# A change to a kernel

A Trainium2 kernel in Tile for eight cores. Each change is traced through the code before it is run; then its result is given, and at the end why.

## The inputs

From the reference program:

~~~python
D_MODEL = 2048
BATCH = 1
SEQ = 512
DEPTH = 1
D_MIX = D_MODEL
D_CONV = D_MIX // 2
CONV_WIDTH = 3
N_HEADS = 8
HEAD_DIM = 128
D_ATTN = N_HEADS * HEAD_DIM
N_KV_HEADS = 2
GQA_GROUP = N_HEADS // N_KV_HEADS
D_KV = N_KV_HEADS * HEAD_DIM
N_BRANCH = 3
CMP_LEN = 32
CMP_STRIDE = 16
CMP_HIDDEN = 256
SLC_LEN = 64
N_SLC = 16
WINDOW = 512
Q_BLOCK = 128
ROPE_THETA = 10000.0
D_FF = 4 * D_MODEL
EPS = 1e-6
FORCE_BONUS = 1e4
D_IN = 3 * D_CONV + D_ATTN + 2 * N_BRANCH * D_KV + N_BRANCH * N_HEADS
kernel_name = "hybrid_shortconv_nsa_adaln_block"
_drawn_inputs = setup_float32
def setup_float32(seed: int = 0) -> dict:
    key = jax.random.key(0)
    ks = jax.random.split(key, 24)
    f32 = jnp.float32
    def nrm(k, shape, s):
        return jax.random.normal(k, shape, f32) * s
    L = DEPTH
    return {
        "x": nrm(ks[0], (BATCH, SEQ, D_MODEL), 1.0),
        "c": nrm(ks[1], (BATCH, D_MODEL), 1.0),
        "w_ada": nrm(ks[2], (L, D_MODEL, 6 * D_MODEL), 0.5 * D_MODEL ** -0.5),
        "b_ada": nrm(ks[3], (L, 6 * D_MODEL), 0.02),
        "norm1_g": 1.0 + nrm(ks[4], (L, D_MODEL), 0.02),
        "w_in": nrm(ks[5], (L, D_MODEL, D_IN), D_MODEL ** -0.5),
        "conv_w": nrm(ks[6], (L, CONV_WIDTH, D_CONV), CONV_WIDTH ** -0.5),
        "conv_b": nrm(ks[7], (L, D_CONV), 0.02),
        "cmp_pe_k": nrm(ks[8], (L, CMP_LEN, HEAD_DIM), 0.1),
        "cmp_pe_v": nrm(ks[9], (L, CMP_LEN, HEAD_DIM), 0.1),
        "cmp_w1_k": nrm(ks[10], (L, CMP_LEN * HEAD_DIM, CMP_HIDDEN), (CMP_LEN * HEAD_DIM) ** -0.5),
        "cmp_w2_k": nrm(ks[11], (L, CMP_HIDDEN, HEAD_DIM), CMP_HIDDEN ** -0.5),
        "cmp_w1_v": nrm(ks[12], (L, CMP_LEN * HEAD_DIM, CMP_HIDDEN), (CMP_LEN * HEAD_DIM) ** -0.5),
        "cmp_w2_v": nrm(ks[13], (L, CMP_HIDDEN, HEAD_DIM), CMP_HIDDEN ** -0.5),
        "gnorm_conv_g": 1.0 + nrm(ks[14], (L, D_CONV), 0.02),
        "gnorm_attn_g": 1.0 + nrm(ks[15], (L, D_ATTN), 0.02),
        "w_out": nrm(ks[16], (L, D_MIX, D_MODEL), D_MIX ** -0.5),
        "norm2_g": 1.0 + nrm(ks[17], (L, D_MODEL), 0.02),
        "w_ff1": nrm(ks[18], (L, D_MODEL, D_FF), D_MODEL ** -0.5),
        "w_ff2": nrm(ks[19], (L, D_FF, D_MODEL), D_FF ** -0.5),
        "normf_g": 1.0 + nrm(ks[20], (D_MODEL,), 0.02),
    }
def setup_float32(seed=0):
    import zlib
    import numpy as np
    out = dict(_drawn_inputs(seed))
    spreads = {}
    factors = {'norm1_g': 7.133,
     'conv_b': 191.53,
     'cmp_pe_k': 8.0,
     'cmp_pe_v': 13.234,
     'gnorm_conv_g': 112.316,
     'gnorm_attn_g': 109.901,
     'norm2_g': 18.091,
     'normf_g': 24.011}
    for name, (base, spread) in spreads.items():
        noise = np.random.default_rng([zlib.crc32(name.encode()), seed]).standard_normal(out[name].shape)
        drawn = base * np.exp(spread * noise) if base else spread * noise
        out[name] = __import__('jax').numpy.asarray(drawn.astype(out[name].dtype))
    for name, factor in factors.items():
        out[name] = (out[name] * factor).astype(out[name].dtype)
    return out
def setup_inputs():
    return {k: jnp.asarray(v).astype(jnp.bfloat16) for k, v in setup_float32(0).items()}
~~~

## The kernel

This version passes the check below. Parts that the changes do not touch are left out, as marked.

~~~python
import numpy as np
import ml_dtypes
import concourse.bass as bass
from concourse import mybir
BF = mybir.dt.bfloat16
F32 = mybir.dt.float32
FP = mybir.dt.float16
ALU = mybir.AluOpType
ACT = mybir.ActivationFunctionType
AX = mybir.AxisListType
EPS = 1e-6
ALL = [list(range(8))]
EIGHT = ("core_a", "core_b", "hbm")
def input_shard_spec():
    return {
        "norm1_g": (None, EIGHT),
        "norm2_g": (None, EIGHT),
        "conv_w": (None, None, EIGHT),
        "conv_b": (None, EIGHT),
        "gnorm_conv_g": (None, EIGHT),
        "gnorm_attn_g": (None, EIGHT),
        "normf_g": (EIGHT,),
# ... lines 23 to 47 left out
def kernel(tc, ins, outs):
    nc = tc.nc
    V, S, G, P, SP = nc.vector, nc.scalar, nc.gpsimd, nc.tensor, nc.sync
    out = outs[0]
    ET = mybir.EngineType
# ... lines 53 to 65 left out
    def spd(after=None, **kw):
        d = SP.dma_start(**kw)
        prev = after or (last[-1] if last else None)
        if prev is not None:
            tc.add_manual_dep(
                d.ins, prev.ins.name,
                mybir.DependencyInfo(mybir.DependencyClass.NoSync, mybir.DependencyReason.SCHED_ONLY),
                reason="issue order",
            )
        last.append(d)
        return d
    def wload(o, i, depth=3):
        ins_ = spd(out=o, in_=i)
        if len(chain) >= depth:
            tc.add_manual_dep(
                ins_.ins,
                chain[-depth].ins.name,
                mybir.DependencyInfo(mybir.DependencyClass.Sync, mybir.DependencyReason.DATA),
                reason="dma depth",
            )
        chain.append(ins_)
        return ins_
    def hold(load, until):
        tc.add_manual_dep(
            load.ins, until.ins.name,
            mybir.DependencyInfo(mybir.DependencyClass.Sync, mybir.DependencyReason.DATA),
            reason="exchange first",
        )
    pending = []
    def fill(ns):
        t = 0
        while pending and t < ns:
            try:
                t += next(pending[0])
            except StopIteration:
                pending.pop(0)
    def drain(gen):
        if gen in pending:
            while pending[0] is not gen:
                fill(1)
            while pending and pending[0] is gen:
                fill(1)
# ... lines 108 to 111 left out
    ):
        def ps(tag, shape, dt=F32):
            n = {"mm": 2, "s": 3, "t": 2, "o": 1}[tag]
            return PS.tile(shape, dt, tag=tag, bufs=n, name="ps_" + tag)
        ident = K.tile([128, 128], BF, name="ident")
        idf = K.tile([128, 128], F32, name="idf")
        cc = K.tile([128, 2], F32, name="cc")
        mhalf = K.tile([128, 4], F32, name="mhalf")
        ones = K.tile([128, 1], BF, name="ones")
        wff1 = K.tile([128, 16, 1024], BF, name="wff1")
        vec = K.tile([128, 40], F32, name="vec")
        xo = K.tile([128, 4, 256], BF, name="xo")
        g12 = K.tile([128, 2, 256], BF, name="g12")
        nfB = K.tile([128, 256], F32, name="nfB")
        m2 = K.tile([128, 4], F32, name="m2")
        e1 = K.tile([128, 8, 4], F32, name="e1")
        hb = K.tile([128, 4 * 8 * 259], BF, name="hb")
        hT = hb[:, 0:8192].bitcast(FP).rearrange("p (k t) -> p k t", k=16)
        h2T = hb[:].rearrange("p (c r f) -> p c r f", c=4, r=8)
        h2p = [K.tile([128, 259], BF, name=f"h2p{c}") for c in range(4)]
        x1b = [K.tile([128, 256], BF, name=f"x1b{c}") for c in range(4)]
        g2c = K.tile([128, 2], FP, name="g2c")
        sc = K.tile([128, 16], FP, name="sc")
        jk2 = K.tile([128, 256], BF, name="jk2")
# ... lines 136 to 138 left out
            V.memset(h2p[c][:, 128:258:129], 0.0)
        def rsq(o, ss, scale, tmp, eng=V):
            eng.tensor_scalar(out=tmp, in0=ss, scalar1=scale, scalar2=EPS, op0=ALU.mult, op1=ALU.add)
            G.tensor_tensor(out=o, in0=tmp, in1=mhalf[:, 0 : o.shape[-1]], op=ALU.pow)
        with tc.sbuf_pool(name="early", bufs=1) as E, tc.sbuf_pool(name="wk", bufs=2) as W:
            tab = E.tile([128, 1280], FP, name="tab")
            msk = E.tile([128, 256], BF, name="msk")
            cosT, sinT = tab[:, 0:512], tab[:, 512:1024]
            rotM, identF = tab[:, 1024:1152], tab[:, 1152:1280]
            causal = msk[:, 0:128]
            cmpb = msk[:, 128:256].rearrange("p (c n) -> p c n", c=4)
            ycA = E.tile([128, 8, 516], BF, name="ycA")
            yaA = [E.tile([128, 8, 129], BF, name=f"yaA{c}") for c in range(4)]
            wgA = E.tile([128, 8, 48], BF, name="wgA")
            kvA = E.tile([128, 8, 512], FP, name="kvA")
            hidA = E.tile([128, 8, 62], F32, name="hidA")
            xnA = E.tile([128, 4, 8, 256], FP, tag="b16", bufs=2, name="xnA")
            ctx1 = tc.collective(
                replica_groups=ALL,
                shared_outs=[xnA[:], e1[:], wgA[:], kvA[:], hidA[:], ycA[:]]
                + [t[:] for t in yaA] + [hb[:]],
                sems=17,
            )
            cc1 = ctx1.__enter__()
            sem = list(cc1.sems)
            def ag(o, i, pat="R p f -> S p R f", a2a=False):
                s = sem.pop(0)
                kw = dict(rearrange=pat) if a2a else dict(repeat=pat)
                inc = cc1.remote_dma_broadcast_einops(o, i, remote_sem=s, **kw)
                cc1.wait_inc(s, inc, acquire=[o])
            crow = E.tile([16, 128], BF, name="crow")
            rows1 = E.tile([14, 128], BF, name="rows1")
            rowsP = E.tile([16, 128], BF, name="rowsP")
            rows3 = E.tile([10, 128], BF, name="rows3")
            ada1 = E.tile([128, 16, 2, 256], BF, tag="b16", bufs=2, name="ada")
            xs = E.tile([128, 2, 512], BF, name="xs")
            xnS = E.tile([128, 2, 512], FP, name="xnS")
            pairF = E.tile([128, 128], F32, name="pairF")
            asrc = ins["w_ada"][0, :, :].rearrange("(k p) (j m) -> p k j m", p=128, j=6)
            S.dma_start(out=tab[:], in_=d_tab[:, :])
            S.dma_start(out=ident[:], in_=d_msk[:, 256:384])
            S.dma_start(out=crow[:], in_=ins["c"][0, :].rearrange("(k p) -> k p", p=128))
            warm = E.tile([128, 4], F32, name="warm")
            S.activation(warm[:], mhalf[:], ACT.Tanh)
            S.dma_start(out=rows1[12:14, :], in_=ins["norm1_g"][0, :].rearrange("(k p) -> k p", p=128))
            bsrc = ins["b_ada"][0, :].rearrange("(j s h m) -> h s j m", j=6, s=8, h=2)
            for h in range(2):
                S.dma_start(out=rows1[6 * h : 6 * h + 6, :], in_=bsrc[h, bass.ds(pidA, 1), :, :])
            f1src = ins["w_ff1"][0, :, :].rearrange("(k p) n -> p k n", p=128)
            wff1_ = []
            def f1load(mp, depth, khs=(0, 1)):
                for kh in khs:
                    wff1_.append(wload(
                        wff1[:, 8 * kh : 8 * kh + 8, 256 * mp : 256 * mp + 256],
                        f1src[:, 8 * kh : 8 * kh + 8, 256 * mp : 256 * mp + 256],
                        depth=depth,
                    ))
            pidS = SP.partition_id()
            for h in range(2):
                spd(
                    out=xs[64 * h : 64 * h + 64, :, :],
                    in_=ins["x"][0, bass.ds(pidS * 64, 64), :].rearrange("t (q h c) -> h t q c", q=2, h=2)[h],
                )
            def ada_load(t, js):
                ls_ = []
                for kh in range(2):
                    for n, j in js:
                        w_ = wload(
                            t[:, 8 * kh : 8 * kh + 8, n, :],
                            asrc[:, 8 * kh : 8 * kh + 8, j, bass.ds(pidS * 256, 256)],
                        )
                        ls_.append(w_)
                return ls_
            ada_load(ada1, [(0, 0), (1, 1)])
            wgp = E.tile([128, 2, 24], BF, name="wgp")
            spd(
                out=wgp[:],
                in_=ins["w_in"][0, bass.ds(pidS * 256, 256), 5632:5656].rearrange("(h p) n -> p h n", p=128),
            )
            wsrc = ins["w_in"][0, :, :].rearrange("(k p) n -> p k n", p=128)
            wkv = E.tile([128, 16, 256], BF, tag="w8", bufs=2, name="wkv")
            fsel = pidS // 2 + pidS // 5 + pidS // 7
            wkv_ = []
            for kh in range(2):
                wkv_ += [None]
                wkv_[kh] = wload(wkv[:, 8 * kh : 8 * kh + 8, :], wsrc[:, 8 * kh : 8 * kh + 8, bass.ds(4096 + fsel * 256, 256)])
            spd(out=cc[:], in_=d_cc[bass.ds(pidS, 1), :, :].rearrange("o p f -> (o p) f"))
            wqc = [E.tile([128, 16, 128], BF, tag="wqc", bufs=4, name=f"wqc{n}") for n in range(4)]
            wq_ = wload(wqc[0][:], wsrc[:, :, bass.ds(3072 + pidS * 128, 128)])
            isk = (pidS // 2) % 2 == 0
            isv = (pidS // 2) % 2 == 1
            cond_a = {}
            def needs(inst, key):
                for d in cond_a[key]:
                    tc.add_manual_dep(
                        inst.ins, d.ins.name,
                        mybir.DependencyInfo(mybir.DependencyClass.Sync, mybir.DependencyReason.DATA),
                        reason="loaded under a condition",
                    )
            def either(key, out_, k_, v_):
                a_ = spd(out=out_, in_=k_, cond=isk)
                b_ = spd(after=last[-2], out=out_, in_=v_, cond=isv)
                cond_a.setdefault(key, []).append(a_)
                tc.declare_no_dep(b_.ins, a_.ins, reason="only one of the two runs")
            spd(out=msk[:], in_=d_msk[:, 0:256])
            either("pe", rowsP[:], ins["cmp_pe_k"][0, :, :], ins["cmp_pe_v"][0, :, :])
            cw1 = E.tile([128, 16, 256], BF, tag="w8", bufs=2, name="cw1")
            for kh in range(2):
                either(
                    "cw1",
                    cw1[:, 8 * kh : 8 * kh + 8, :],
                    *[
                        ins[nm][0, :, :].rearrange("(l p) n -> p l n", p=128)[:, 8 * kh : 8 * kh + 8, :]
                        for nm in ("cmp_w1_k", "cmp_w1_v")
                    ],
                )
            wb_ = []
            for n, off in ((1, 1024), (2, 2048)):
                for kh in range(2):
                    wb_.append(wload(
                        wqc[n][:, 8 * kh : 8 * kh + 8, :],
                        wsrc[:, 8 * kh : 8 * kh + 8, bass.ds(off + pidS * 128, 128)],
                    ))
            spd(out=rows3[0:2, :], in_=ins["norm2_g"][0, :].rearrange("(k p) -> k p", p=128))
            spd(out=rows3[2:5, :], in_=ins["conv_w"][0, :, :])
            spd(out=rows3[5:6, :], in_=ins["conv_b"][:, :])
            spd(out=rows3[6:7, :], in_=ins["gnorm_conv_g"][:, :])
            spd(out=rows3[7:8, :], in_=ins["gnorm_attn_g"][:, :])
            spd(out=rows3[8:10, :], in_=ins["normf_g"][:].rearrange("(k p) -> k p", p=128))
            for kh in range(2):
                wload(wqc[3][:, 8 * kh : 8 * kh + 8, :], wsrc[:, 8 * kh : 8 * kh + 8, bass.ds(pidS * 128, 128)])
            cw2 = E.tile([128, 2, 2, 128], BF, name="cw2")
            for n, nm in enumerate(("cmp_w2_k", "cmp_w2_v")):
                spd(out=cw2[:, n, :, :], in_=ins[nm][0, :, :].rearrange("(t p) n -> p t n", p=128))
            ada2 = E.tile([128, 16, 1, 256], BF, tag="b16", bufs=2, name="ada2")
            ada_load(ada2, [(0, 2)])
            wout = E.tile([128, 16, 256], BF, tag="w8", bufs=2, name="wout")
            wosrc = ins["w_out"][0, :, :].rearrange("(k p) n -> p k n", p=128)
            for kh in (1, 0):
                wload(wout[:, 8 * kh : 8 * kh + 8, :], wosrc[:, 8 * kh : 8 * kh + 8, :])
            spd(
                out=xo[:], in_=ins["x"][0, :, bass.ds(pidS * 256, 256)].rearrange("(c p) m -> p c m", p=128)
            )
            ada3 = E.tile([128, 16, 2, 256], BF, tag="b16", bufs=2, name="ada3")
            ada_load(ada3, [(0, 3), (1, 4)])
            f1load(0, 2)
            f1load(1, 4)
            f1load(2, 6)
            f1load(3, 6)
            def b_of(j):
                return vec[:, j : j + 7 : 6]
# ... lines 290 to 296 left out
                                pg[:, 2 * (n - ns[0]) + h, :],
                                lhsT=lhs(kt, n, h),
                                rhs=sc[:, kt : kt + 1].to_broadcast([128, w]),
                                start=(kt == 0 and n == ns[0] and h == 0),
                                stop=(kt == 15 and n == ns[-1] and h == 1),
                            )
                            yield 33
            def steps(g, n=1000):
                for _ in range(n):
                    if next(g, None) is None:
                        return
            jk = E.tile([128, 2, 512], BF, tag="jkz", name="jk")
            sab = E.tile([128, 2], F32, name="sab")
            rr = E.tile([128, 1], F32, name="rr")
            tmp1 = E.tile([128, 1], F32, name="tmp1")
            V.memset(pairF[:], 0.0)
            for a in range(2):
                for b in range(2):
                    V.tensor_copy(pairF[64 * a : 64 * a + 64, 64 * b : 64 * b + 64], ident[64 * a : 64 * a + 64, 64 * a : 64 * a + 64])
            def modulate(kt):
                R, h = kt // 2, kt % 2
                j = (kt % 4) * 64
                src = xnA[:, kt // 4, :, j : j + 64]
                dst = hT[:, kt, :].rearrange("p (r t) -> p r t", r=8)
                if kt % 4 == 3:
                    return S.activation(
                        dst, src, ACT.Identity, bias=e1[:, R, 2 + h : 3 + h], scale=e1[:, R, h : h + 1]
                    )
                else:
                    return V.tensor_scalar(
                        out=dst, in0=src, scalar1=e1[:, R, h : h + 1],
                        scalar2=e1[:, R, 2 + h : 3 + h], op0=ALU.mult, op1=ALU.add,
                    )
            pc = ps("t", [128, 16], BF)
            P.transpose(pc[:], crow[:], ident[0:16, 0:16])
            cT = E.tile([128, 16], F32, name="cT")
            V.tensor_copy(cT[:], pc[:])
            th = E.tile([128, 16], F32, name="th")
            S.activation(th[:], cT[:], ACT.Tanh, scale=0.5)
            V.tensor_scalar(out=th[:], in0=th[:], scalar1=0.5, scalar2=0.5, op0=ALU.mult, op1=ALU.add)
            V.tensor_tensor(out=sc[:], in0=th[:], in1=cT[:], op=ALU.mult)
            S.activation(jk[:, 0, :], xs[:, 0, :], ACT.Square, accum_out=sab[:, 0:1])
            V.scalar_tensor_tensor(
                out=jk[:, 1, :], in0=xs[:, 1, :], scalar=1.0, in1=xs[:, 1, :],
                op0=ALU.mult, op1=ALU.mult, accum_out=sab[:, 1:2],
            )
            pss = ps("t", [128, 1])
            for n in range(2):
                P.matmul(pss[:], lhsT=pairF[:], rhs=sab[:, n : n + 1], start=(n == 0), stop=(n == 1))
            rsq(rr[:], pss[:], 1.0 / 2048, tmp1[:])
            dg = E.tile([128, 128], FP, name="dg")
            V.tensor_scalar(out=dg[:], in0=ident[:], scalar1=rr[:], scalar2=None, op0=ALU.mult)
            for q in range(2):
                pt = ps("mm", [128, 4, 128])
                for k in range(4):
                    P.matmul(
                        pt[:, k, :], lhsT=xs[:, q, k * 128 : (k + 1) * 128], rhs=dg[:], start=True, stop=True
                    )
                cp = (S.copy, V.tensor_copy)[q](
                    xnS[:, q, :].rearrange("p (h k t) -> p k h t", h=2, k=4),
                    pt[:].rearrange("p k (h t) -> p k h t", h=2),
                )
                if q == 0:
                    hold(wkv_[0], cp)
            def xpiece(g):
                ag(xnA[:, g, :, :], xnS[:, g // 2, 256 * (g % 2) : 256 * (g % 2) + 256])
            xpiece(0)
            pv = ps("t", [128, 14], BF)
            P.transpose(pv[:], rows1[:], ident[0:14, 0:14])
            V.tensor_copy(vec[:, 0:14], pv[:])
            pg = ps("t", [128, 4, 1])
            e1p = E.tile([128, 4], F32, name="e1p")
            t1 = E.tile([128, 2], F32, name="t1")
            ge1 = gemv(ada1, pg)
            steps(ge1, 32)
            steps(ge1)
            V.tensor_tensor(out=e1p[:, 2:4], in0=pg[:, 0:2, 0], in1=b_of(0), op=ALU.add)
            V.tensor_tensor(out=t1[:], in0=pg[:, 2:4, 0], in1=b_of(1), op=ALU.add)
            e1done = V.scalar_tensor_tensor(
                out=e1p[:, 0:2], in0=t1[:], scalar=1.0, in1=vec[:, 12:14], op0=ALU.add, op1=ALU.mult
            )
            hold(wkv_[1], e1done)
            ag(e1[:], e1p[:])
            xpiece(1)
            V.tensor_copy(idf[:], ident[:])
            pwm = ps("o", [128, 512])
            for _ in range(7):
# ... lines 384 to 388 left out
            for kt in range(1, 16):
                md = modulate(kt)
                if kt == 2:
                    hold(wq_, md)
            ag(wgA[:], wgp[:].rearrange("p h n -> p (h n)"))
            ckv = E.tile([128, 512], FP, tag="c1", name="ckv")
            skv = E.tile([128, 512], FP, tag="c2", name="skv")
            V.tensor_scalar(out=ckv[:], in0=cosT, scalar1=cc[:, 0:1], scalar2=cc[:, 1:2], op0=ALU.mult, op1=ALU.add)
            V.tensor_scalar(out=skv[:], in0=sinT, scalar1=cc[:, 0:1], scalar2=None, op0=ALU.mult)
            def projg(w, pm, k0=0, k1=16):
                for kt in range(k0, k1):
                    P.matmul(pm[:], lhsT=w(kt), rhs=hT[:, kt, :], start=(kt == 0), stop=(kt == 15))
                    yield 263
            def rope1(pm, scale):
                u = W.tile([128, 512], FP, name="u")
                S.activation(u[:], pm[:], ACT.Copy, scale=scale)
                return u
            def rope2(u, co, si, dst):
                pr = ps("t", [128, 512])
                P.matmul(pr[:], lhsT=rotM, rhs=u[:], start=True, stop=True)
                a = W.tile([128, 512], FP, bufs=1, name="ra")
                b = W.tile([128, 512], FP, bufs=1, name="rb")
                V.tensor_tensor(out=a[:], in0=u[:], in1=co, op=ALU.mult)
                V.tensor_tensor(out=b[:], in0=pr[:], in1=si, op=ALU.mult)
                return V.tensor_tensor(out=dst, in0=a[:], in1=b[:], op=ALU.add)
            kvS = E.tile([128, 8, 512], FP, name="kvS")
            pm0 = ps("mm", [128, 512])
# ... lines 416 to 432 left out
            wg = E.tile([128, 16, 3], BF, name="wg")
            V.tensor_copy(wg[:], wgA[:].rearrange("p r (h n) -> p (r h) n", h=2)[:, :, bass.ds(pidV * 3, 3)])
            ag(kvA[:], kvS[:], "R p S f -> S p R f", a2a=True)
            steps(gq)
            uq = rope1(pmq, 128.0 ** -0.5)
            Gt = E.tile([128, 2, 2, 32], FP, name="Gt")
            G.memset(Gt[:], 0.0)
            kvc = E.tile([128, 3, 512], FP, name="kvc")
            V.memset(kvc[:, 2, :], 0.0)
            for g in range(2):
                kvdone = V.tensor_copy(kvc[:, g, 0:496], kvS[:, 4 * g, bass.ds((pidV % 2) * 16, 496)])
            hold(wb_[2], kvdone)
            pv2 = ps("t", [128, 16], BF)
            needs(P.transpose(pv2[:], rowsP[:], ident[0:16, 0:16]), "pe")
            V.tensor_copy(kvc[:, 2, 0:16], pv2[:])
            def vec2():
                pv3 = ps("t", [128, 10], BF)
                P.transpose(pv3[:], rows3[:], ident[0:10, 0:10])
                V.tensor_copy(vec[:, 14:24], pv3[:])
            pgt = ps("o", [128, 4, 3])
            for c in range(4):
                for kt in range(16):
                    P.matmul(
                        pgt[:, c, :], lhsT=hT[:, kt, c * 128 : (c + 1) * 128], rhs=wg[:, kt, :],
                        start=(kt == 0), stop=(kt == 15),
                    )
            qT = E.tile([128, 512], FP, name="qT")
            rope2(uq, cosT, sinT, qT[:])
            gate = E.tile([128, 4, 3], F32, name="gate")
            S.activation(gate[:], pgt[:], ACT.Tanh, scale=0.5)
            V.tensor_scalar(out=gate[:], in0=gate[:], scalar1=0.5, scalar2=0.5, op0=ALU.mult, op1=ALU.add)
            vm = E.tile([128, 1], F32, name="vm")
            V.tensor_scalar(out=vm[:], in0=cmpb[:, 0, 0:1], scalar1=0.0, scalar2=None, op0=ALU.is_ge)
            V.tensor_tensor(out=gate[:, 0, 0:1], in0=gate[:, 0, 0:1], in1=vm[:], op=ALU.mult)
            hidS = E.tile([128, 8, 62], F32, name="hidS")
            phs = []
            for t in range(2):
                ph = ps("s", [128, 93])
                for l in range(16):
                    mm = P.matmul(
                        ph[:].rearrange("p (g j) -> p g j", g=3),
                        lhsT=cw1[:, l, t * 128 : (t + 1) * 128], rhs=kvc[:, :, l : l + 481 : 16],
                        start=(l == 0), stop=(l == 15),
                    )
                    if t == 0 and l == 0:
                        needs(mm, "cw1")
                phs.append(ph)
                pec = E.tile([128, 1], F32, name=f"pec{t}")
                V.tensor_copy(pec[:], ph[:, 62:63])
                for g in range(2):
                    V.tensor_scalar(
                        out=hidS[:, 4 * g : 4 * g + 4, 31 * t : 31 * t + 31],
                        in0=ph[:, 31 * g : 31 * g + 31].unsqueeze(1).to_broadcast([128, 4, 31]),
                        scalar1=pec[:], scalar2=None, op0=ALU.add,
                    )
            ag(hidA[:], hidS[:], "R p S f -> S p R f", a2a=True)
            ycp = E.tile([128, 516], BF, name="ycp")
            cv = {}
            def conv():
                pm = ps("mm", [128, 512])
                yield from projg(lambda kt: wqc[1][:, kt, :], pm)
                cv["uc"] = E.tile([128, 512], BF, tag="c1", name="ucs")
                S.copy(cv["uc"][:], pm[:])
                pm = ps("mm", [128, 512])
                yield from projg(lambda kt: wqc[2][:, kt, :], pm)
                cv["h"] = pm
                pm = ps("mm", [128, 512])
                yield from projg(lambda kt: wqc[3][:, kt, :], pm)
                cv["b"] = pm
            def conv1():
                vpad = E.tile([128, 514], BF, tag="c2", name="vpad")
                G.memset(vpad[:, 0:2], 0.0)
                V.tensor_tensor(out=vpad[:, 2:514], in0=cv["h"][:], in1=cv["uc"][:], op=ALU.mult)
                z = E.tile([128, 512], F32, tag="jkz", name="z")
                S.activation(z[:], vpad[:, 2:514], ACT.Identity, bias=vec[:, 19:20], scale=vec[:, 18:19])
                cv["z"], cv["v"] = z, vpad
            def conv2():
                z, vpad = cv["z"], cv["v"]
                for k in (1, 0):
                    V.scalar_tensor_tensor(
                        out=z[:], in0=vpad[:, k : k + 512], scalar=vec[:, 16 + k : 17 + k], in1=z[:],
                        op0=ALU.mult, op1=ALU.add,
                    )
            def conv3():
                z = cv["z"]
                V.tensor_tensor(out=z[:], in0=cv["b"][:], in1=z[:], op=ALU.mult)
                ysq = E.tile([128, 512], BF, tag="c1", name="ysq")
                S.activation(ysq[:], z[:], ACT.Square)
                V.tensor_scalar(out=ycp[:, 0:512], in0=z[:], scalar1=vec[:, 20:21], scalar2=None, op0=ALU.mult)
                conv.ysq = ysq
            def conv_end():
                pq = ps("t", [128, 4])
                for c in range(4):
                    P.matmul(
                        pq[:, c : c + 1], lhsT=conv.ysq[:, c * 128 : (c + 1) * 128], rhs=ones[:],
                        start=True, stop=True,
                    )
                V.tensor_copy(ycp[:, 512:516], pq[:])
                ag(ycA[:], ycp[:])
            gcol = E.tile([128, 6], FP, name="gcol")
            def mod_g(n, tag):
                pg = ps(tag, [128, 2, 32])
                yield from gemv(ada2, pg, (n,))
                V.tensor_tensor(
                    out=gcol[:, 2 * n : 2 * n + 2], in0=pg[:, :, 0], in1=b_of(2 if n == 0 else 5), op=ALU.add
                )
            def bcast(n, dst, tag="t"):
                pb = ps(tag, [128, 256])
                for h in range(2):
                    P.matmul(
                        pb[:, h * 128 : (h + 1) * 128],
                        lhsT=gcol[:, 2 * n + h : 2 * n + h + 1].to_broadcast([128, 128]), rhs=identF,
                        start=True, stop=True,
                    )
                S.copy(dst, pb[:])
            def fold1(kh):
                V.tensor_tensor(
                    out=wout[:, 4 * kh : 4 * kh + 4, :], in0=wout[:, 4 * kh : 4 * kh + 4, :],
                    in1=g12[:, 0:1, :].to_broadcast([128, 4, 256]), op=ALU.mult,
                )
            def mod_n2():
                pg = ps("s", [128, 4, 32])
                yield from gemv(ada3, pg)
                V.tensor_tensor(out=m2[:, 2:4], in0=pg[:, 0:2, 0], in1=b_of(3), op=ALU.add)
                t2 = E.tile([128, 2], F32, name="t2")
                V.tensor_tensor(out=t2[:], in0=pg[:, 2:4, 0], in1=b_of(4), op=ALU.add)
                V.scalar_tensor_tensor(
                    out=m2[:, 0:2], in0=t2[:], scalar=1.0, in1=vec[:, 14:16], op0=ALU.add, op1=ALU.mult
                )
                S.copy(h2p[0][:, 128:258:129], m2[:, 2:4])
            g_conv, g_g1, g_n2 = conv(), mod_g(0, "o"), mod_n2()
            pending += [g_conv]
            kcT = E.tile([128, 32], FP, name="kcT")
            vcm = E.tile([32, 128], FP, name="vcm")
            def gelu():
                hx = E.tile([128, 2, 62], F32, name="hx")
                ha = E.tile([128, 2, 62], F32, name="ha")
                V.tensor_tensor(out=hx[:], in0=hidA[:, 0:4:2, :], in1=hidA[:, 1:4:2, :], op=ALU.add)
                V.tensor_tensor(out=ha[:], in0=hx[:], in1=hx[:], op=ALU.mult)
                V.scalar_tensor_tensor(
                    out=ha[:], in0=ha[:], scalar=1.0 / 0.044715, in1=hx[:], op0=ALU.add, op1=ALU.mult
                )
                S.activation(ha[:], ha[:], ACT.Tanh, scale=0.7978845608028654 * 0.044715)
                return hx, ha
            def gelu2(hx, ha):
                V.scalar_tensor_tensor(
                    out=Gt[:, :, :, 0:31], in0=ha[:].rearrange("p k (t j) -> p k t j", t=2), scalar=1.0,
                    in1=hx[:].rearrange("p k (t j) -> p k t j", t=2), op0=ALU.add, op1=ALU.mult,
                )
            def cmp2():
                pk = ps("s", [128, 2, 128])
                for t in range(2):
                    P.matmul(
                        pk[:, 0, 0:32], lhsT=cw2[:, 0, t, :], rhs=Gt[:, 0, t, :], start=(t == 0), stop=(t == 1)
                    )
                for t in range(2):
                    P.matmul(
                        pk[0:32, 1, :], lhsT=Gt[:, 1, t, :], rhs=cw2[:, 1, t, :], start=(t == 0), stop=(t == 1)
                    )
                S.activation(kcT[:], pk[:, 0, 0:32], ACT.Copy, scale=0.5)
                S.activation(vcm[:], pk[0:32, 1, :], ACT.Copy, scale=0.5)
            kT = {1: kvA[:, 4, :], 2: kvA[:, 6, :]}
            vN = {}
            for b, sl in ((1, 5), (2, 7)):
                vN[b] = E.tile([128, 4, 128], FP, name=f"vN{b}")
            def vtrans():
                for b, sl in ((1, 5), (2, 7)):
                    pt = ps("t", [128, 4, 128], FP)
                    for kb in range(4):
                        P.transpose(pt[:, kb, :], kvA[:, sl, kb * 128 : (kb + 1) * 128], identF)
                    S.copy(vN[b][:], pt[:])
            def busy(n):
                pw = ps("mm", [128, 512])
                for _ in range(n):
                    P.matmul(pw[:], lhsT=identF, rhs=tab[:, 0:512], start=True, stop=True)
            st = [dict() for _ in range(4)]
            ptc = E.tile([32, 4, 128], BF, name="ptc")
            def a_s(c):
                a_s1(c)
                a_s2(c)
            def a_s1(c):
# ... lines 614 to 616 left out
                d["nm"] = W.tile([128, 2], F32, name="nm")
                d["rs"] = W.tile([128, 2], F32, name="rs")
                d["p"], d["sp"] = {}, {}
                for b in (1, 2):
# ... lines 621 to 623 left out
                    P.matmul(sp[:, n - 128 : n], lhsT=qc, rhs=kT[b][:, n - 128 : n], start=True, stop=False)
                    P.matmul(sp[:, n - 128 : n], lhsT=ident[:], rhs=causal, start=False, stop=True)
                    d["sp"][b] = sp
            def a_s2(c):
                n = (c + 1) * 128
                d = st[c]
                for b in (1, 2):
                    sp = d["sp"][b]
                    V.tensor_reduce(out=d["nm"][:, b - 1 : b], in_=sp[:], axis=AX.X, op=ALU.max, negate=True)
                    pb = W.tile([128, n], BF, tag=f"pb{b}", name=f"pb{b}")
                    S.activation(
                        pb[:], sp[:], ACT.Exp, bias=d["nm"][:, b - 1 : b], accum_out=d["rs"][:, b - 1 : b]
                    )
                    d["p"][b] = pb
            def a_d(c):
                d = st[c]
                V.reciprocal(d["rs"][:], d["rs"][:])
                V.tensor_tensor(out=d["rs"][:], in0=d["rs"][:], in1=gate[:, c, 1:3], op=ALU.mult)
                d["dg"] = {}
                for b in (1, 2):
                    dg = W.tile([128, 128], BF, tag="dgw", bufs=4, name="dgw")
                    V.tensor_scalar(
                        out=dg[:], in0=ident[:], scalar1=d["rs"][:, b - 1 : b], scalar2=None, op0=ALU.mult
                    )
                    d["dg"][b] = dg
            def a_t(c):
                d = st[c]
                d["pt"] = {}
                for b in (1, 2):
                    pt = ps("t", [128, (c + 1) * 128])
                    for kb in range(c + 1):
                        P.matmul(
                            pt[:, kb * 128 : (kb + 1) * 128], lhsT=d["p"][b][:, kb * 128 : (kb + 1) * 128],
                            rhs=d["dg"][b][:], start=True, stop=True,
                        )
                    pts = E.tile([128, (c + 1) * 128], BF, name=f"pts{c}{b}")
                    if b == 1:
                        V.tensor_copy(pts[:], pt[:])
                    else:
                        S.copy(pts[:], pt[:])
                    d["pt"][b] = pts
            cm = {}
            def x_s():
                sp = ps("s", [128, 4, 32])
                for c in range(4):
                    P.matmul(
                        sp[:, c, :], lhsT=qT[:, c * 128 : (c + 1) * 128], rhs=kcT[:], start=True, stop=False
                    )
                    P.matmul(sp[:, c, :], lhsT=ident[:], rhs=cmpb[:, c, :], start=False, stop=True)
                nm = E.tile([128, 4], F32, name="nmc")
                rs = E.tile([128, 4], F32, name="rsc")
                V.tensor_reduce(out=nm[:], in_=sp[:], axis=AX.X, op=ALU.max, negate=True)
                pc_ = E.tile([128, 4, 32], BF, name="pcmp")
                for c in range(4):
                    S.activation(
                        pc_[:, c, :], sp[:, c, :], ACT.Exp, bias=nm[:, c : c + 1], accum_out=rs[:, c : c + 1]
                    )
                cm["p"], cm["rs"] = pc_, rs
            def x_d():
                rs = cm["rs"]
                V.reciprocal(rs[:], rs[:])
                V.tensor_tensor(out=rs[:], in0=rs[:], in1=gate[:, :, 0], op=ALU.mult)
                cm["dg"] = []
                for c in range(4):
                    dg = W.tile([128, 128], BF, tag="dgc", bufs=4, name="dgc")
                    V.tensor_scalar(out=dg[:], in0=ident[:], scalar1=rs[:, c : c + 1], scalar2=None, op0=ALU.mult)
                    cm["dg"].append(dg)
            def x_t():
                pt = ps("t", [32, 4, 128])
                for c in range(4):
                    P.matmul(pt[:, c, :], lhsT=cm["p"][:, c, :], rhs=cm["dg"][c][:], start=True, stop=True)
                S.copy(ptc[:], pt[:])
            def a_o(c):
                d = st[c]
                po = ps("s", [128, 128])
                P.matmul(po[:], lhsT=vcm[:], rhs=ptc[:, c, :], start=True, stop=False)
                for b in (1, 2):
                    for kb in range(c + 1):
                        P.matmul(
                            po[:], lhsT=vN[b][:, kb, :], rhs=d["pt"][b][:, kb * 128 : (kb + 1) * 128],
                            start=False, stop=(b == 2 and kb == c),
                        )
                d["yap"] = W.tile([128, 129], BF, bufs=4, name="yap")
                d["sq"] = W.tile([128, 128], BF, bufs=4, name="sq")
                S.activation(d["sq"][:], po[:], ACT.Square)
                S.activation(d["yap"][:, 0:128], po[:], ACT.Copy, scale=vec[:, 21:22])
            def a_q(c):
                d = st[c]
                pq = ps("o", [128, 1])
                P.matmul(pq[:], lhsT=d["sq"][:], rhs=ones[:], start=True, stop=True)
                cp = V.tensor_copy(d["yap"][:, 128:129], pq[:])
                ag(yaA[c][:], d["yap"][:])
            rc = E.tile([128, 4], F32, name="rc")
            sc4 = E.tile([128, 4], F32, name="sc4")
            tc4 = E.tile([128, 4], F32, name="tc4")
            ra = E.tile([128, 4], F32, name="ra1")
            sa4 = E.tile([128, 4], F32, name="sa4")
            ta4 = E.tile([128, 4], F32, name="ta4")
            def ra_of(c):
                for k in (c, c + 1):
                    V.tensor_reduce(
                        out=sa4[:, k : k + 1], in_=yaA[k][:, :, 128:129].rearrange("p r c -> p c r"),
                        axis=AX.X, op=ALU.add,
                    )
                rsq(ra[:, c : c + 2], sa4[:, c : c + 2], 1.0 / 1024, ta4[:, c : c + 2])
            def rc_of():
                rd = V.tensor_reduce(
                    out=sc4[:], in_=ycA[:, :, 512:516].rearrange("p r c -> p c r"), axis=AX.X, op=ALU.add
                )
                hold(wff1_[0], rd)
                for k in (0, 2):
                    rsq(rc[:, k : k + 2], sc4[:, k : k + 2], 1.0 / 1024, tc4[:, k : k + 2])
# ... lines 736 to 786 left out
            def r2_of(hf, eng=V):
                s2 = K.tile([128, 2], F32, name=f"s2{hf}")
                r2 = K.tile([128, 2], F32, name=f"r2{hf}")
                part = h2T[:, 2 * hf : 2 * hf + 2, :, 258]
                if eng is V:
                    V.tensor_reduce(out=s2[:], in_=part, axis=AX.X, op=ALU.add)
                else:
                    s8 = K.tile([128, 2, 4], F32, name="s8")
                    eng.tensor_tensor(out=s8[:], in0=part[:, :, 0:4], in1=part[:, :, 4:8], op=ALU.add)
                    eng.tensor_tensor(out=s8[:, :, 0:2], in0=s8[:, :, 0:2], in1=s8[:, :, 2:4], op=ALU.add)
                    eng.tensor_tensor(out=s2[:], in0=s8[:, :, 0], in1=s8[:, :, 1], op=ALU.add)
                rsq(r2[:], s2[:], 1.0 / 2048, s2[:], eng)
                return r2
            def o_a(c, mid=None):
                pw = ps("mm", [128, 256])
                for R in range(8):
                    if mid and R == 6:
                        mid()
                    P.matmul(
                        pw[:], lhsT=yaA[c][:, R, 0:128], rhs=wout[:, 8 + R, :],
                        start=(R == 0), stop=(R == 7),
                    )
                st[c]["pw"] = pw
            def o_u(c):
                u1 = W.tile([128, 256], F32, bufs=4, name="u1")
                V.scalar_tensor_tensor(
                    out=u1[:], in0=st[c]["pw"][:], scalar=ra[:, c : c + 1], in1=xo[:, c, :],
                    op0=ALU.mult, op1=ALU.add,
                )
                st[c]["u1"] = u1
            def o_c(c, mid=None):
                d = st[c]
                pw = ps("s", [128, 256])
                for R in range(8):
                    if mid and R == 5:
                        mid()
                    P.matmul(
                        pw[:], lhsT=ycA[:, R, c * 128 : (c + 1) * 128], rhs=wout[:, R, :],
                        start=(R == 0), stop=(R == 7),
                    )
                d["pc"] = pw
            def o_s(c):
                d = st[c]
                V.scalar_tensor_tensor(
                    out=x1b[c][:], in0=d["pc"][:], scalar=rc[:, c : c + 1], in1=d["u1"][:], op0=ALU.mult, op1=ALU.add
                )
                with nc.allow_low_precision(reason="partial sum of squares travels as bf16"):
                    S.activation(jk2[:], x1b[c][:], ACT.Square, accum_out=h2p[c][:, 258:259])
            def o_t(c):
                px = ps("t", [128, 2, 128], BF)
                for h in range(2):
                    P.transpose(px[:, h, :], x1b[c][:, h * 128 : (h + 1) * 128], ident[:])
                V.tensor_scalar(
                    out=h2p[c][:, 0:128], in0=px[:, 0, :], scalar1=m2[:, 0:1], scalar2=None, op0=ALU.mult,
# ... lines 841 to 844 left out
                if c == 1:
                    hold(wff1_[1], d_)
                ag(h2T[:, c, :, :], h2p[c][:])
            def f1(hf, m, pf=None, k0=0, k1=16):
                w = 129 if hf == 0 else 128
                pf = pf or ps("mm", [128, 2, w])
                for kt in range(k0, k1):
                    R, h = kt // 2, kt % 2
                    P.matmul(
                        pf[:], lhsT=wff1[:, kt, m * 128 : (m + 1) * 128],
                        rhs=h2T[:, 2 * hf : 2 * hf + 2, R, 129 * h : 129 * h + w],
                        start=(kt == 0), stop=(kt == 15),
                    )
                return pf
# ... lines 859 to 889 left out
        with tc.sbuf_pool(name="late", bufs=1) as L, tc.sbuf_pool(name="wk2", bufs=2) as W:
            ada4 = [W.tile([128, 4, 256], BF, tag="fo", bufs=4, name="ada4") for _ in range(4)]
            wff2 = L.tile([128, 64, 256], BF, name="wff2")
            f2src = ins["w_ff2"][0, :, :].rearrange("(k p) n -> p k n", p=128)
            wff2_ = []
            for q in range(8):
                w_ = wload(wff2[:, 8 * q : 8 * q + 8, :], f2src[:, 8 * q : 8 * q + 8, :], 20 if q > 4 else 3)
                wff2_.append(w_)
            ada4_ = [
                wload(ada4[k][:], asrc[:, 4 * k : 4 * k + 4, 5, bass.ds(pidS * 256, 256)], 20) for k in range(4)
            ]
            aT = [L.tile([128, 8, 8, 256], BF, name=f"aT{h}") for h in range(2)]
            fA = [L.tile([128, 8, 257], BF, name=f"fA{c}") for c in range(3)]
            fH = [L.tile([128, 8, 128], BF, name=f"fH{h}") for h in range(2)]
            ssl = L.tile([128, 2], F32, name="ssl")
            sA = L.tile([128, 8, 2], F32, name="sA")
            r2B = L.tile([128, 4, 128], F32, name="r2B")
            shw = L.tile([128, 8], F32, name="shw")
            with tc.collective(
                replica_groups=ALL, shared_outs=[t[:] for t in aT] + [t[:] for t in fA] + [t[:] for t in fH] + [sA[:]], sems=14
            ) as cc1:
                sem = list(cc1.sems)
                def ag2(o, i, pat):
                    s = sem.pop(0)
                    inc = cc1.remote_dma_broadcast_einops(o, i, remote_sem=s, repeat=pat)
                    cc1.wait_inc(s, inc, acquire=[o])
                def r2_bc(hf, r2):
                    hi = W.tile([128, 2], BF, name="r2hi")
                    lo = W.tile([128, 2], BF, name="r2lo")
# ... lines 919 to 921 left out
                    for c in range(2):
                        for n, part in enumerate((hi, lo)):
                            P.matmul(
                                pr[:, c, :], lhsT=part[:, c : c + 1].to_broadcast([128, 128]), rhs=ident[:],
                                start=(n == 0), stop=(n == 1),
                            )
                    S.copy(r2B[:, 2 * hf : 2 * hf + 2, :], pr[:])
                def f1e(hf, m, pf, dst):
                    if hf == 0:
                        V.tensor_copy(shw[:, m : m + 1], pf[:, 0, 128:129])
                    t = W.tile([128, 2, 128], F32, name="t")
                    V.tensor_tensor(
                        out=t[:], in0=pf[:, :, 0:128], in1=r2B[:, 2 * hf : 2 * hf + 2, :], op=ALU.mult
                    )
                    rl = W.tile([128, 256], F32, name="rl")
                    S.activation(rl[:], t[:].rearrange("p a b -> p (a b)"), ACT.Relu, bias=shw[:, m : m + 1])
                    return V.tensor_tensor(out=dst, in0=rl[:], in1=rl[:], op=ALU.mult)
                def g2_a():
                    pg = ps("o", [128, 2, 1])
                    steps(gemv(None, pg, (0,), lambda kt, n, h: ada4[kt // 4][:, kt % 4, h * 128 : (h + 1) * 128]))
                    V.tensor_tensor(out=g2c[:], in0=pg[:, :, 0], in1=b_of(5), op=ALU.add)
                def g2_b():
                    pb = ps("o", [128, 256])
                    for h in range(2):
                        P.matmul(
                            pb[:, h * 128 : (h + 1) * 128],
                            lhsT=g2c[:, h : h + 1].to_broadcast([128, 128]), rhs=ident[:],
                            start=True, stop=True,
                        )
                    S.copy(g12[:, 1, :], pb[:])
                for hf in range(2):
                    for mp in range(4):
                        ap_ = W.tile([128, 2, 256], BF, tag="ap", bufs=8, name="ap")
# ... lines 955 to 988 left out
                def resid(c, pf, lo, n, fp, ss):
                    tt = W.tile([128, n], F32, name=f"tt{n}")
                    V.tensor_tensor(out=tt[:], in0=pf[:], in1=g12[:, 1, lo : lo + n], op=ALU.mult)
                    V.tensor_tensor(out=tt[:], in0=tt[:], in1=x1b[c][:, lo : lo + n], op=ALU.add)
                    jk3 = W.tile([128, n], BF, name=f"jk3{n}")
                    with nc.allow_low_precision(reason="partial sum of squares travels as bf16"):
                        S.activation(jk3[:], tt[:], ACT.Square, accum_out=ss)
                    V.tensor_tensor(out=fp, in0=tt[:], in1=nfB[:, lo : lo + n], op=ALU.mult)
                def rfac(src):
                    sf = W.tile([128, 1], F32, name="sf")
                    rf = W.tile([128, 1], F32, name="rf")
                    V.tensor_reduce(out=sf[:], in_=src, axis=AX.XY, op=ALU.add)
                    rsq(rf[:], sf[:], 1.0 / 2048, sf[:])
                    return rf
                def store(c, q, fo):
                    return (SP, S)[q].dma_start(
                        out=out[0, c * 128 : (c + 1) * 128, 1024 * q : 1024 * q + 1024],
                        in_=fo.rearrange("p r f -> p (r f)"),
                    )
                def send(c, pf):
                    fp = W.tile([128, 257], BF, name="fp")
                    resid(c, pf, 0, 256, fp[:, 0:256], fp[:, 256:257])
                    ag2(fA[c][:], fp[:], "R p f -> S p R f")
                def final(c):
                    rf = rfac(fA[c][:, :, 256:257])
                    fos = []
                    for q in range(2):
                        fo = W.tile([128, 4, 256], BF, tag="fo", bufs=4, name="fo")
                        V.tensor_scalar(
                            out=fo[:], in0=fA[c][:, 4 * q : 4 * q + 4, 0:256], scalar1=rf[:], scalar2=None,
                            op0=ALU.mult,
                        )
                        fos.append(fo)
                    return fos
                def stores(c, fos):
                    return [store(c, q, fos[q][:]) for q in range(2)]
                fps = W.tile([128, 2, 128], BF, name="fps")
                fol = W.tile([128, 8, 256], BF, bufs=1, name="fol")
                def half(h):
                    pf = ff2(3, 128 * h, 128)
                    resid(3, pf, 128 * h, 128, fps[:, h, :], ssl[:, h : h + 1])
                    if h:
                        ag2(sA[:], ssl[:], "R p f -> S p R f")
                    ag2(fH[h][:], fps[:, h, :], "R p f -> S p R f")
# ... lines 1033 to 1052 left out
~~~

## The check

Each version is built for the chip and then run in the instruction-level simulator with its race detector on. The run must end, and the outputs must be finite and agree with the reference within bounds. A version can fail by a data race, a semaphore race, a deadlock, NaN or inf, wrong values, a read of memory that it has not written, or a refusal by the build. The simulator fills memory that was never written with NaN and refuses most reads of bytes that still belong to an earlier tile. Tile gives a tile its slot at its first write; tiles of one tag take their slots in the order in which the code first writes them, while other ready work may be reordered; a deadlock over slots is found when the kernel is built.

## Change 1, to the kernel above

~~~diff
--- before.py
+++ after.py
@@ -151,7 +151,7 @@
             yaA = [E.tile([128, 8, 129], BF, name=f"yaA{c}") for c in range(4)]
             wgA = E.tile([128, 8, 48], BF, name="wgA")
             kvA = E.tile([128, 8, 512], FP, name="kvA")
-            hidA = E.tile([128, 8, 62], F32, name="hidA")
+            hidA = E.tile([128, 8, 62], BF, name="hidA")
             xnA = E.tile([128, 4, 8, 256], FP, tag="b16", bufs=2, name="xnA")
             ctx1 = tc.collective(
                 replica_groups=ALL,
@@ -194,11 +194,10 @@
                         depth=depth,
                     ))
             pidS = SP.partition_id()
-            for h in range(2):
-                spd(
-                    out=xs[64 * h : 64 * h + 64, :, :],
-                    in_=ins["x"][0, bass.ds(pidS * 64, 64), :].rearrange("t (q h c) -> h t q c", q=2, h=2)[h],
-                )
+            spd(
+                out=xs[:].rearrange("(h t) q c -> h t q c", h=2),
+                in_=ins["x"][0, bass.ds(pidS * 64, 64), :].rearrange("t (q h c) -> h t q c", q=2, h=2),
+            )
             def ada_load(t, js):
                 ls_ = []
                 for kh in range(2):
@@ -269,7 +268,7 @@
                 wload(wqc[3][:, 8 * kh : 8 * kh + 8, :], wsrc[:, 8 * kh : 8 * kh + 8, bass.ds(pidS * 128, 128)])
             cw2 = E.tile([128, 2, 2, 128], BF, name="cw2")
             for n, nm in enumerate(("cmp_w2_k", "cmp_w2_v")):
-                spd(out=cw2[:, n, :, :], in_=ins[nm][0, :, :].rearrange("(t p) n -> p t n", p=128))
+                spd(out=cw2[:, n, :, :], in_=ins[nm][0, :, :].rearrange("(p t) n -> p t n", p=128))
             ada2 = E.tile([128, 16, 1, 256], BF, tag="b16", bufs=2, name="ada2")
             ada_load(ada2, [(0, 2)])
             wout = E.tile([128, 16, 256], BF, tag="w8", bufs=2, name="wout")
@@ -464,14 +463,14 @@
             vm = E.tile([128, 1], F32, name="vm")
             V.tensor_scalar(out=vm[:], in0=cmpb[:, 0, 0:1], scalar1=0.0, scalar2=None, op0=ALU.is_ge)
             V.tensor_tensor(out=gate[:, 0, 0:1], in0=gate[:, 0, 0:1], in1=vm[:], op=ALU.mult)
-            hidS = E.tile([128, 8, 62], F32, name="hidS")
+            hidS = E.tile([128, 8, 62], BF, name="hidS")
             phs = []
             for t in range(2):
                 ph = ps("s", [128, 93])
                 for l in range(16):
                     mm = P.matmul(
                         ph[:].rearrange("p (g j) -> p g j", g=3),
-                        lhsT=cw1[:, l, t * 128 : (t + 1) * 128], rhs=kvc[:, :, l : l + 481 : 16],
+                        lhsT=cw1[:, l, t:256:2], rhs=kvc[:, :, l : l + 481 : 16],
                         start=(l == 0), stop=(l == 15),
                     )
                     if t == 0 and l == 0:
~~~

### Trace

**1. Hunks in the diff's order.**
- a. `hidA` goes from F32 to BF: pool E, the destination of the second all-to-all exchange, listed in `shared_outs`. A partition's row goes from 8·62·4 = 1984 bytes to 992.
- b. The two loads of `xs` become one. The destination is `xs[:].rearrange("(h t) q c -> h t q c", h=2)` and the source keeps all of `h t q c`. It is issued on SP through `spd`.
- c. The `cw2` source view goes from `"(t p) n -> p t n"` to `"(p t) n -> p t n"`.
- d. `hidS` goes from F32 to BF, the exchange's source.
- e. The stationary slice of `cw1` goes from `t * 128 : (t + 1) * 128` to `t:256:2`.

No pool tag, PSUM tag or semaphore count changes in any printed line.

**2. Hunks a and d: the type across the exchange.** The writer is `V.tensor_scalar(out=hidS[:, 4 * g : 4 * g + 4, 31 * t : 31 * t + 31], ...)`, which reads fp32 `ph` in PSUM and adds the fp32 `pec[:]`. Its output is in SBUF, so the 4-byte rule for PSUM writes does not bear on it. For t=0 it covers columns 0..30 and for t=1 columns 31..61. g=0 covers slots 0..3 and g=1 slots 4..7, so all 496 elements are written. At t=1 a run starts at byte 62, a multiple of 2, which is legal for bf16.

`ag(hidA[:], hidS[:], "R p S f -> S p R f", a2a=True)` has bf16 at both ends, so no cast is asked of the transfer. Each slot has 62 elements on both sides. The order stays `wait_inc(s, inc, acquire=[o])`, with `inc` taken from the call itself, so no hand-kept count goes stale.

**3. Readers of `hidA`.** `V.tensor_tensor(out=hx[:], in0=hidA[:, 0:4:2, :], in1=hidA[:, 1:4:2, :], op=ALU.add)` reads slots 0,2 and 1,3. Both inputs are bf16 and `hx` stays F32. Is the rounding large? A bf16 half-step is at most 1/256 of a partial, and two partials are added before GELU. Weights and many exchanged tiles are already bf16. Nothing here is near a gross error, though the bound is not printed. No `accum_out` is involved, so the low-precision check on accumulations has no subject.

**4. Hunks c and e: does the hidden index still match?** Before, block t, partition p held hidden unit 128t+p in both `ph` and `cw2`. Now `lhsT=cw1[:, l, t:256:2]` has 128 columns: for t=0 they are 0,2,…,254 and for t=1 they are 1,3,…,255. Output partition p is therefore hidden unit 2p+t.

In `cw2[p, t, :]` the new view puts row 2p+t. At p=0 that is rows 0 and 1, at p=64 rows 128 and 129, at p=127 rows 254 and 255. `cmp2` contracts `cw2[:, 0, t, :]` with `Gt[:, 0, t, :]` over p and then sums over t. `gelu2` keeps t through `(t j)`. The sums cover the same 256 units with matching weights, for k and v alike.

**5. Legality of the strided stationary operand.** The last index for t=1 is 255, inside 256. The partition dimension is still `cw1`'s dim 0 and the step is two elements. The Trainium skill's TensorE page gives fast weight load a column-step range of -1,023 to 1,024, and 2 lies within it. `pec` takes column 62 of the same `ph`, so the positional term is permuted identically. Closed by `rhs=kvc[:, :, l : l + 481 : 16]`, which shares that one `lhsT`.

**6. The `cw2` load itself.** For fixed n, destination `cw2[:, n, :, :]` has 128 partitions of 2×128 elements. The source gives partition p a contiguous 256-element run. Partitions stay in dim 0 with the same element count, so it closes.

**7. Hunk b: the two orders of elements.** For h=0,t=0 the source starts at column 0 of token `pidS*64`. q moves it by 1024, h by 512, t by 2048, c by 1. The destination partition is 64h+t: (0,0)→0, (0,63)→63, (1,0)→64, (1,63)→127. As an index map this equals the old pair, with 2·64·2·512 = 131072 elements on each side.

**8. Is that map expressible as a transfer?** The source's four steps are 512, 2048, 1024, 1, with counts 2, 64, 2, 512. h to t cannot merge, since 64 steps of 2048 do not make 512. t to q cannot merge, nor q to c, since 512 contiguous elements do not reach the step of 1024. Four real dimensions remain.

The destination as written has h stepping 64 partitions, t stepping one partition, then q and c. Its partition movement is spread over two dimensions. The removed loop took `[h]`, leaving `t q c` on the source and one partition dimension on `xs[64 * h : 64 * h + 64, :, :]`. The other printed plain loads likewise leave at most three non-unit dimensions: `asrc` p,k,m; `xo` p,c,m; `bsrc` j,m after h and a length-one s.

**9. What the chip makes of it.** The Trainium skill's DMA page warns against an SBUF-side pattern whose non-leading dimension steps whole partitions: partitions come from dim 0 only, and later steps run on inside that partition's row. Here t is such a dimension. Could h and t be folded back into one dimension of 128 partitions? By index the destination alone allows it, the source does not; as written, the destination keeps h in dim 0 and t behind it. The page's exemption is a destination walked through a shape register; the printed `bass.ds(pidS * 64, 64)` is on the source side only.

**10. How that would surface.** The page describes the vendor's path as building and then mis-addressing. On that reading only partitions 0 and 64 start properly, and later t would run 2048 bytes at a time past `xs`. `S.activation(jk[:, 0, :], xs[:, 0, :], ACT.Square, ...)` would then read 126 partitions never loaded. Before any such read, the builder must accept a four-dimensional transfer whose partition axis is split. Whether it refuses, or carries out the flat map, is not shown by a printed line.

**11. Side effects on queue order.** `last` has one entry fewer. `either` uses `last[-2]` after its own first `spd`, with earlier loads still in the list. `chain` is fed only by `wload`, so depths are unchanged. No hold names the `xs` load.

**12. Weighing.** The dtype and permutation hunks close. The fault lies in the `xs` load: four unmergeable dimensions and a destination that steps partitions in its second one. It is met on every schedule and is first met when the instruction is built. The forecast is a refusal there; the next most likely outcomes are unwritten `xs` at the Square, or acceptance of the flat map and a pass.

Verdict before the run: the build refuses it (chance of passing: 24 in 100).

### Result

The version read memory that it had not written, or went out of bounds.

~~~text
concourse.bass_interp.WorkerFailure: Worker process crashed during simulation: 1 (exit code 1), 3 (exit code 1), 5 (exit code 1), 6 (exit code 1), 7 (exit code 1), 8 (exit code 1)
Worker 1 raised ValueError: xs_160: access pattern [[65536, 2], [512, 128], [1, 512]] at element offset 0, with 2-byte elements, spans bytes [0, 131072) of each partition, counted from the tensor's first byte there, but the tensor's bytes there are [0, 2048). On trn2 a run past the end does not wrap into the next partition: it lands on whatever is allocated after the tensor in the same one. Keep the access inside the tensor, or allocate one tensor that covers the whole range
(The other workers' errors are in this exception's `raised`, and on stderr.)
~~~

## Trying a fix

Steps 8 to 10 found this fault in the merged load of `xs`. The message's `[65536, 2]` is h stepping 64 partitions of 1024 elements, and `[512, 128], [1, 512]` is t and q run together inside a partition: 131072 bytes against a row of 2048. The repair needs a partition axis in dim 0 alone, hence one load per h.

~~~diff
--- before.py
+++ after.py
@@ -195,8 +195,9 @@
                     ))
             pidS = SP.partition_id()
-            spd(
-                out=xs[:].rearrange("(h t) q c -> h t q c", h=2),
-                in_=ins["x"][0, bass.ds(pidS * 64, 64), :].rearrange("t (q h c) -> h t q c", q=2, h=2),
-            )
+            for h in range(2):
+                spd(
+                    out=xs[64 * h : 64 * h + 64, :, :],
+                    in_=ins["x"][0, bass.ds(pidS * 64, 64), :].rearrange("t (q h c) -> h t q c", q=2, h=2)[h],
+                )
             def ada_load(t, js):
                 ls_ = []
~~~

Each load now has t as its one partition dimension, 64 rows from partition 0 or 64, and stays inside the 2048 bytes of `xs`. The list `last` regains its entry and no count changes. The bf16 exchange of `hidS` and the permutation of `cw1` with `cw2` remain and run for the first time. The permutation closes by index. The remaining risk is rounding of the partial sums, or an exchange whose smaller slots of 124 bytes meet a rule not printed. Chance of passing: 88 in 100.

The patched version passed the check.

The run confirms that with one load per h the transfer of `xs` is accepted and the whole change passes; it was not run on a chip. The patch cures the fault by giving up the merged load, as the kernel had it before. The bf16 exchange and the permutation passed together, so neither is proven alone. "Steps 8 to 10 found this fault" is too wide: step 8 denies that t and q merge, and they do.

## Why change 1 failed

The deciding rule is on the Trainium skill's DMA page: an SBUF-side DMA pattern takes its partitions from dim 0 only, and later steps run along the same partition. Before the change, `xs[64 * h : 64 * h + 64, :, :]` protected each load, since its dim 0 holds all of its 64 partitions and its later dims q and c stay inside one row.

The fault is real on the chip as well: that page records, as measured on trn2, that such a transfer builds and runs and that its data lands in unrelated SBUF bytes.

The trace in hindsight. Steps 7 and 9 reached the right line and the right rule. Step 8 turned the forecast. It said of the source "nor q to c" correctly, but also that t and q cannot merge, without computing it: t steps 2048, and q has 2 steps of 1024, so 2·1024 = 2048 and they fold, step 1024, count 128. Both sides are three-dimensional, so "Four real dimensions remain" is false, in step 8 and again in the "four-dimensional transfer" of step 10. The number of dimensions gave step 12 no ground for a refusal, and its other ground, the partition step, is one that step 10 itself reads as building.

Step 10 saw t run past `xs` but put the failure at the later `S.activation(jk[:, 0, :], xs[:, 0, :], ...)`. The transfer itself already runs past its row, which could be computed before any run. Step 12's "first met when the instruction is built" is false too: the message comes from a worker during simulation, so the build had accepted the load.

Step 7's index equality holds only for flat indexing. Steps 2 to 6, on the bf16 exchange and the permutation, agree with the pass of the patched version.

To carry over. When a DMA's SBUF side has its partition axis spread over two dimensions, in a merged load or any other, compute the access pattern and compare what its later dimensions span with one partition's row. Before counting dimensions, fold two adjacent ones where the inner count times the inner step equals the outer step, on both sides of the transfer, but keep the SBUF side's dim 0, which gives the partitions, apart.
